# A change to a kernel

A Trainium2 kernel in Tile for eight cores. Each change is traced through the code before it is run; then its result is given, and at the end why.

## The inputs

From the reference program:

~~~python
D_MODEL = 1024
BATCH = 1
SEQ = 1024
DEPTH = 1
N_META = 16
D_CONV = D_MODEL
CONV_WIDTH = 31
N_HEADS = 8
HEAD_DIM = 128
N_KV_HEADS = 2
N_IDX_HEADS = 8
IDX_DIM = 64
TOPK_MAX = 256
D_FF = 2816
FFN_CONV_WIDTH = 3
ROPE_THETA = 10000.0
Q_BLOCK = 128
EPS = 1e-6
META_BONUS = 1e30
COLS = (
    2 * D_CONV,
    N_HEADS * HEAD_DIM,
    N_KV_HEADS * HEAD_DIM,
    N_KV_HEADS * HEAD_DIM,
    N_IDX_HEADS * IDX_DIM,
    IDX_DIM,
    N_IDX_HEADS,
    2 * D_MODEL,
)
D_IN_PROJ = sum(COLS)
kernel_name = "hybrid_conformer_dsa_gated_block"
_drawn_inputs = setup_float32
def setup_float32(seed: int = 0) -> dict:
    key = jax.random.key(0)
    ks = jax.random.split(key, 20)
    f32 = jnp.float32
    def nrm(k, shape, scale):
        return jax.random.normal(k, shape, f32) * scale
    def gain(k, shape):
        return 1.0 + 0.05 * jax.random.normal(k, shape, f32)
    return {
        "x": jax.random.normal(ks[0], (BATCH, SEQ, D_MODEL), f32),
        "meta_tokens": nrm(ks[1], (N_META, D_MODEL), 1.0),
        "mix_norm_g": gain(ks[2], (DEPTH, D_MODEL)),
        "w_in": nrm(ks[3], (DEPTH, D_MODEL, D_IN_PROJ), D_MODEL ** -0.5),
        "conv_ln_g": gain(ks[4], (DEPTH, D_CONV)),
        "conv_ln_b": nrm(ks[5], (DEPTH, D_CONV), 0.01),
        "conv_dw_w": nrm(ks[6], (DEPTH, CONV_WIDTH, D_CONV), CONV_WIDTH ** -0.5),
        "conv_dw_b": nrm(ks[7], (DEPTH, D_CONV), 0.01),
        "conv_pw_out": nrm(ks[8], (DEPTH, D_CONV, D_MODEL), D_CONV ** -0.5),
        "attn_w_o": nrm(ks[9], (DEPTH, N_HEADS * HEAD_DIM, D_MODEL), (N_HEADS * HEAD_DIM) ** -0.5),
        "w_merge_out": nrm(ks[10], (DEPTH, D_MODEL, D_MODEL), D_MODEL ** -0.5),
        "ffn_norm_g": gain(ks[11], (DEPTH, D_MODEL)),
        "ffn_up": nrm(ks[12], (DEPTH, D_MODEL, 2 * D_FF), D_MODEL ** -0.5),
        "ffn_dw_w": nrm(ks[13], (DEPTH, FFN_CONV_WIDTH, 2 * D_FF), FFN_CONV_WIDTH ** -0.5),
        "ffn_dw_b": nrm(ks[14], (DEPTH, 2 * D_FF), 0.01),
        "ffn_down": nrm(ks[15], (DEPTH, D_FF, D_MODEL), D_FF ** -0.5),
        "final_norm_g": gain(ks[16], (D_MODEL,)),
    }
def setup_float32(seed=0):
    import zlib
    import numpy as np
    out = dict(_drawn_inputs(seed))
    spreads = {}
    factors = {'conv_ln_g': 2.789, 'conv_ln_b': 8.0, 'conv_dw_b': 8.0, 'ffn_dw_b': 8.0}
    for name, (base, spread) in spreads.items():
        noise = np.random.default_rng([zlib.crc32(name.encode()), seed]).standard_normal(out[name].shape)
        drawn = base * np.exp(spread * noise) if base else spread * noise
        out[name] = __import__('jax').numpy.asarray(drawn.astype(out[name].dtype))
    for name, factor in factors.items():
        out[name] = (out[name] * factor).astype(out[name].dtype)
    return out
def setup_inputs():
    return {k: jnp.asarray(v).astype(jnp.bfloat16) for k, v in setup_float32(0).items()}
~~~

## The kernel

This version passes the check below. Parts that the changes do not touch are left out, as marked.

~~~python
import numpy as np
import ml_dtypes
from concourse import mybir
import concourse.bass as bass
AF = mybir.ActivationFunctionType
ALU = mybir.AluOpType
AX = mybir.AxisListType
F32 = mybir.dt.float32
BF = mybir.dt.bfloat16
GROUPS = [list(range(8))]
AXES = ("core_a", "core_b", "hbm")
D = 1024
S = 1024
NM = 16
DFF = 2816
EPS = 1e-6
NEG = -1e30
NB = 9
NW = 6
NE = 8
HEAT0 = 9
TOPK = 256
def input_shard_spec():
    return {
        "x": (None, AXES, None),
        "conv_dw_w": (None, None, AXES),
        "conv_dw_b": (None, AXES),
    }
def _bf(a):
    return np.ascontiguousarray(np.asarray(a, np.float32).astype(ml_dtypes.bfloat16))
# ... lines 31 to 50 left out
    cs = []
# ... lines 52 to 74 left out
    big = n > kk
# ... lines 76 to 82 left out
def kernel(tc, ins, outs):
    nc = tc.nc
    T = {k: nc.inline_tensor(v, name="tab_" + k) for k, v in _tables().items()}
    w_in = ins["w_in"][0]
    def kview(w):
        return w.rearrange("(k p) c -> p k c", p=128)
    from contextlib import ExitStack
    with ExitStack() as es:
        P = es.enter_context(tc.sbuf_pool(name="pers", bufs=1))
        W = es.enter_context(tc.sbuf_pool(name="wts", bufs=NW))
        PS = es.enter_context(tc.psum_pool(name="ps", bufs=1))
        es_e = ExitStack()
        E = es_e.enter_context(tc.sbuf_pool(name="early", bufs=1))
        L = es_e.enter_context(tc.sbuf_pool(name="late", bufs=1))
        def b1(dt=F32):
            return PS.tile([128, 512 if dt == F32 else 1024], dt, tag="b1", bufs=4, name="b1")
        def b2():
            return PS.tile([128, 1024], F32, tag="b2", bufs=2, name="b2")
        KEEP = {"mats", "ft", "dwT", "gfb", "ki_all", "kv_all", "hT_all", "ga_rx", "gb_rx", "c_rx", "hb_rx",
                "sTb", "h3", "fo", "fs", "warm", "sel", "hb_tx", "vA", "lnh", "xT", "kTm", "vm"}
        LATE = {"csq", "ls", "zc", "zT", "mb", "qT", "vb", "osb", "oT", "mix", "att", "ssq", "sT", "sg2", "rs", "lmeta",
                "qm", "ml", "m8", "mp", "mpT", "pm", "pmT"}
        def SYNC():
            return mybir.DependencyInfo(mybir.DependencyClass.Sync, mybir.DependencyReason.DATA)
        def follow(later, earlier):
            tc.add_manual_dep(later.ins, earlier.ins.name,
                              mybir.DependencyInfo(mybir.DependencyClass.NoSync, mybir.DependencyReason.DATA),
                              reason="issue order")
        def pt(shape, dt, name):
            return (P if name in KEEP else L if name in LATE else E).tile(shape, dt, name=name)
        mm = nc.tensor.matmul
        V, A, G = nc.vector, nc.scalar, nc.gpsimd
        ET = mybir.EngineType
        es_m = ExitStack()
        es_m.enter_context(tc.manual_schedule(engines={ET.PE, ET.SP, ET.Pool}))
        big = []
        def load(dst, src, lag=2, dep=None):
            i = nc.sync.dma_start(out=dst, in_=src)
            if len(big) >= lag:
                tc.add_manual_dep(i.ins, big[-lag].ins.name, SYNC(), reason="pace")
            if dep is not None:
                tc.add_manual_dep(i.ins, dep.ins.name, SYNC(), reason="order")
            big.append(i)
        def wtile(shape, pool=None, tag="w", bufs=None):
            t = (pool or W).tile([128, 4096], BF, tag=tag, name="w", **({"bufs": bufs} if bufs else {}))
            n = int(np.prod(shape[1:]))
            v = t[:, 0:n]
            if len(shape) == 3:
                return v.rearrange("p (a b) -> p a b", a=shape[1])
            return v.rearrange("p (a b c) -> p a b c", a=shape[1], b=shape[2])
        wi = kview(w_in)
        xo = pt([128, D], BF, "xo")
        xm = pt([16, D], BF, "xm")
        nc.sync.dma_start(out=xo[:], in_=ins["x"][0])
        w_qi = E.tile([128, 8, 584], BF, tag="bg", name="w_qi")
        nc.sync.dma_start(out=w_qi[:, :, 512:584], in_=wi[:, :, 4096:4168])
        for i in range(2):
            nc.sync.dma_start(out=w_qi[:, 4 * i:4 * i + 4, 0:512], in_=wi[:, 4 * i:4 * i + 4, 3584:4096])
        mats = pt([128, 6, 128], BF, "mats")
        A.dma_start(out=mats[:], in_=T["mats"][:, :, :])
        ident, rotq, roti, ones, rep = (mats[:, i, :] for i in range(5))
        delta = mats[:, 5, 0:32]
        ft = pt([128, 64], F32, "ft")
        A.dma_start(out=ft[:], in_=T["f"][:, :])
        pid_a = nc.scalar.partition_id()
        cs = pt([128, 4, 144], BF, "cs")
        A.dma_start(out=cs[:, :, 16:144], in_=T["cs"][:, :, bass.ds(pid_a * 128 + 16, 128)])
        vecA = pt([32, 128], BF, "vecA")
        vecG = pt([8, 128], BF, "vecG")
        vecB = pt([128, 2, 128], BF, "vecB")
        dummy = E.tile([128, 512], BF, tag="xs", bufs=2, name="dummy")
        V.memset(dummy[:], 0.5)
        qz = pt([128, 8, 128], BF, "qz")
        V.memset(qz[:], 0.0)
        def heat(n, w=512):
            ps = b1()
            for _ in range(n):
                mm(ps[:, 0:w], lhsT=dummy[:, 0:128], rhs=dummy[:, 0:w], start=True, stop=True)
        def rows(v):
            return v.flatten().rearrange("(r c) -> r c", c=128)
# ... lines 163 to 174 left out
        wk4 = E.tile([128, 512], BF, tag="sg", bufs=2, name="wk4")
        V.memset(wk4[0:36, :], 0.0)
        wk4 = wk4[:].rearrange("v (g p c) -> v g p c", g=4, p=4)
        brow = E.tile([128, 512], BF, tag="sa", bufs=2, name="brow")
        for p in range(4):
            nc.sync.dma_start(out=wk4[5 - p:36 - p, :, p, :],
                              in_=ins["conv_dw_w"][0].rearrange("k (g c) -> k g c", g=4))
        for p in range(4):
            nc.sync.dma_start(out=brow[0:1, :].rearrange("o (g p c) -> o g p c", g=4, p=4)[:, :, p, :],
                              in_=ins["conv_dw_b"][:, :].rearrange("o (g c) -> o g c", g=4))
        pid = nc.sync.partition_id()
        w_kv = wtile([128, 8, 512])
        w_tp = pt([128, 8, 4, 128], BF, "w_tp")
        TPC = (0, 1024, 4168, 5192)
        def load_tp(i, dep=None):
            load(w_tp[:, :, i, :], wi[:, :, bass.ds(pid * 128 + TPC[i], 128)], dep=dep)
        w_q = [wtile([128, 8, 512]) for _ in range(2)]
        ki_all = pt([128, 8, 128], BF, "ki_all")
        kv_all = pt([128, 8, 512], BF, "kv_all")
        hT_all = pt([128, 8, 8, 128], BF, "hT_all")
        ga_rx = pt([128, 8, 130], BF, "ga_rx")
        gb_rx = pt([128, 8, 130], BF, "gb_rx")
        c_rx = pt([128, 8, 130], BF, "c_rx")
        hb_rx = pt([128, 8, 2, 16], BF, "hb_rx")
        fa = hT_all[:].rearrange("p r k c -> p r (k c)")
        cc = es.enter_context(tc.collective(
            replica_groups=GROUPS,
            shared_outs=[ki_all[:], kv_all[:], hT_all[:], ga_rx[:], gb_rx[:], c_rx[:], hb_rx[:]],
            sems=9))
        incs = {}
        def send(i, dst, src, **kw):
            incs[i] = cc.remote_dma_broadcast_einops(dst, src, remote_sem=cc.sems[i], **kw)
        def recv(i, dst):
            cc.wait_inc(cc.sems[i], incs[i], acquire=[dst])
        warm = pt([128, 2], F32, "warm")
        V.memset(warm[:], 1.0)
        A.activation(warm[:, 0:1], warm[:, 1:2], AF.Abs_reciprocal_sqrt)
        vA = pt([128, 32], F32, "vA")
        hT = pt([128, 8, 144], BF, "hT")
        xT = pt([128, 8, 130], BF, "xT")
        ss = pt([128, 8], F32, "ss")
        junk = [E.tile([128, 1072], BF, tag="s2", bufs=4, name="junk")[:, 0:D] for _ in range(2)]
        hh = [E.tile([128, 1072], BF, tag="s2", bufs=4, name="hh")[:, 0:D] for _ in range(2)]
        A.activation(junk[0][:], xo[:], AF.Square, accum_out=ss[:, 0:1])
        A.activation(ss[:, 2:3], ss[:, 0:1], AF.Abs_reciprocal_sqrt, scale=1.0 / D, bias=ft[:, 28:29])
        V.tensor_scalar(hh[0][:], xo[:], ss[:, 2:3], None, ALU.mult)
        heat(HEAT0)
        tp = b1(BF)
        gmix = pt([128, 8], F32, "gmix")[:]
        nc.tensor.transpose(tp[:, 0:8], vecG[:], ident[0:8, 0:8])
        V.tensor_copy(gmix, tp[:, 0:8])
        for half in range(2):
            tp = b1(BF)
            for k in range(4):
                kk = 4 * half + k
                nc.tensor.transpose(tp[:, k * 128:k * 128 + 128], hh[0][:, kk * 128:kk * 128 + 128], ident)
            V.tensor_tensor(hT[:, 4 * half:4 * half + 4, 16:144], tp[:, 0:512].rearrange("p (k n) -> p k n", k=4),
                            gmix[:, 4 * half:4 * half + 4].unsqueeze(2).to_broadcast([128, 4, 128]), ALU.mult)
        hT_own = pt([128, 8, 128], BF, "hT_own")
        heat(2)
        def rope(ps, reps, fin):
            m = reps * 128
            xs = E.tile([128, 512], BF, tag="xs", bufs=2, name="xs")
            A.copy(xs[:, 0:m], ps)
            yield
            rp = b1()
            mm(rp[:, 0:m], lhsT=roti, rhs=xs[:, 0:m], start=True, stop=True)
            t1 = E.tile([128, 512], BF, tag="t1", bufs=2, name="t1")
            t2 = E.tile([128, 512], BF, tag="t2", bufs=2, name="t2")
            def v3(a):
                return a[:, 0:m].rearrange("p (r n) -> p r n", r=reps)
            cb = cs[:, 2, 16:144].unsqueeze(1).to_broadcast([128, reps, 128])
            sb = cs[:, 3, 16:144].unsqueeze(1).to_broadcast([128, reps, 128])
            V.tensor_tensor(v3(t1), v3(xs), cb, ALU.mult)
            V.tensor_tensor(v3(t2), v3(rp), sb, ALU.mult)
            yield fin(v3(t1), v3(t2))
        def rope_p(ps, n, w, c0, out):
            m = n * w
            xs = E.tile([128, 512], BF, tag="xs", bufs=2, name="xs")
            A.copy(xs[:, 0:m], ps)
            yield
            rp = b1()
            mm(rp[:, 0:m], lhsT=rotq, rhs=xs[:, 0:m], start=True, stop=True)
            t1 = E.tile([128, 512], BF, tag="t1", bufs=2, name="t1")
            t2 = E.tile([128, 512], BF, tag="t2", bufs=2, name="t2")
            A.copy(t2[:, 0:m], rp[:, 0:m])
            def v3(a):
                return a[:, 0:m].rearrange("p (r n) -> p r n", r=n)
            cb = cs[:, 0, c0:c0 + w].unsqueeze(1).to_broadcast([128, n, w])
            sb = cs[:, 1, c0:c0 + w].unsqueeze(1).to_broadcast([128, n, w])
            G.tensor_tensor(v3(t1), v3(xs), cb, ALU.mult)
            G.tensor_tensor(v3(t2), v3(t2), sb, ALU.mult)
            G.tensor_tensor(out, v3(t1), v3(t2), ALU.add)
            yield
        ki_own = pt([128, 128], BF, "ki_own")
        ps = b1()
        for k in range(8):
            for i in range(2):
                mm(ps[64 * i:64 * i + 64, 0:128], lhsT=w_qi[:, k, 512:576], rhs=hT[:, k, 16:144],
                   start=k == 0, stop=k == 7, skip_group_check=True)
        r_ki = rope(ps[:, 0:128], 1,
                    lambda a, b: V.tensor_tensor(ki_own[:].unsqueeze(1), a, b, ALU.add))
        next(r_ki)
        ps = b1()
        for t in range(4):
            for k in range(8):
                mm(ps[:, t * 128:t * 128 + 128], lhsT=w_qi[:, k, t * 128:t * 128 + 128], rhs=hT[:, k, 16:144],
                   start=k == 0, stop=k == 7)
            if t == 0:
                ki_done = next(r_ki)
                send(0, ki_all[:], ki_own[:], repeat="R p f -> S p R f")
                G.tensor_copy(hT_own[:], hT[:, :, 16:144])
                send(2, hT_all[:], hT_own[:], repeat="R p k f -> S p R k f")
        A.activation(junk[1][0:16, :], xm[:], AF.Square, accum_out=ss[0:16, 4:5])
        A.activation(ss[0:16, 6:7], ss[0:16, 4:5], AF.Abs_reciprocal_sqrt, scale=1.0 / D, bias=ft[0:16, 28:29])
        V.tensor_scalar(hh[1][0:16, :], xm[:], ss[0:16, 6:7], None, ALU.mult)
        def qfin(a, b):
            for i in range(2):
                V.tensor_tensor(qz[64 * i:64 * i + 64, i:8:2, :], a[64 * i:64 * i + 64], b[64 * i:64 * i + 64], ALU.add)
        r_qi = rope(ps[:], 4, qfin)
        next(r_qi)
        widx = pt([128, 8], F32, "widx")
        pw_ = b1()
        for k in range(8):
            mm(pw_[:, 0:8], lhsT=hT[:, k, 16:144], rhs=w_qi[:, k, 576:584], start=k == 0, stop=k == 7)
        tp = b1(BF)
        nc.tensor.transpose(tp[:, 0:32], vecA[:], ident[0:32, 0:32])
        next(r_qi)
        V.tensor_copy(widx[:], pw_[:, 0:8])
        V.tensor_copy(vA[:], tp[:, 0:32])
        dgw = pt([128, 8, 128], BF, "dgw")
        for h in range(8):
            V.tensor_scalar(dgw[:, h, :], ident, widx[:, h:h + 1], None, ALU.mult)
        gffn = vA[:, 8:16]
        lnh = pt([128, 16], F32, "lnh")
        V.tensor_scalar(lnh[:], vA[:, 16:32], 0.5, None, ALU.mult)
        tp = b1(BF)
        for g in range(4):
            nc.tensor.transpose(tp[:, 36 * g:36 * g + 36], wk4[0:36, g, :, :].rearrange("v p c -> v (p c)"),
                                ident[0:36, 0:36])
        w4 = pt([128, 4, 36], BF, "w4")
        V.tensor_scalar(w4[:], tp[:, 0:144].rearrange("p (g v) -> p g v", g=4), 0.5, None, ALU.mult)
        Dg = E.tile([128, 8, 584], BF, tag="bg", name="Dg")[:].rearrange("p a b -> p (a b)")[:, 0:4 * 36 * 32]
        Dg = Dg.rearrange("p (g v c) -> p g v c", g=4, v=36)
        def build_D(g):
            G.tensor_tensor(Dg[:, g], w4[:, g, :].unsqueeze(2).to_broadcast([128, 36, 32]),
                            delta.unsqueeze(1).to_broadcast([128, 36, 32]), ALU.mult)
        tp = b1(BF)
        for k in range(8):
            nc.tensor.transpose(tp[:, k * 128:k * 128 + 128], xo[:, k * 128:k * 128 + 128], ident)
        A.copy(xT[:, :, 2:130], tp[:].rearrange("p (k n) -> p k n", k=8))
        tp = b1(BF)
        for k in range(8):
            nc.tensor.transpose(tp[:, k * 16:k * 16 + 16], hh[1][0:16, k * 128:k * 128 + 128], ident[0:16, 0:16])
        V.tensor_tensor(hT[:, :, 0:16], tp[:, 0:128].rearrange("p (k n) -> p k n", k=8),
                        gmix.unsqueeze(2).to_broadcast([128, 8, 16]), ALU.mult)
        tp = b1(BF)
# ... lines 332 to 336 left out
        for i in range(2):
            nc.tensor.transpose(tp[:, 88 * i:88 * i + 88], vecB[0:88, i, :], ident[0:88, 0:88])
        A.copy(dwT[:], tp[:, 0:176])
        cm = pt([128, 1024], BF, "cm")
        nc.sync.dma_start(out=cm[:], in_=T["cm"][:, bass.ds(1024 - pid * 128, 1024)])
        rowt = pt([128, 16], F32, "rowt")
        nc.sync.dma_start(out=rowt[:], in_=T["row"][:, bass.ds(pid, 1), :].rearrange("p a b -> p (a b)"))
        vis = L.tile([128, 1024], BF, tag="pe", bufs=2, name="vis")
        load(w_kv, wi[:, :, 3072:3584], dep=ki_done)
        load_tp(1)
        load_tp(0)
        load_tp(2)
        load_tp(3)
        for i in range(2):
            load(w_q[i], wi[:, :, 2048 + 512 * i:2560 + 512 * i])
        G.tensor_scalar(vis[:], cm[:], -1.0, None, ALU.is_ge)
        build_D(0)
        recv(0, ki_all[:])
        acc = b2()
        rr = {}
        def dots(h):
            r = rr[h] = E.tile([128, 1072], BF, tag="s2", bufs=4, name="relu")[:, 0:1024]
            for i in range(2):
                dp = b1()
                mm(dp[:], lhsT=qz[:, h, :], rhs=ki_all[:, 4 * i:4 * i + 4, :], start=True, stop=True)
                if i == 0:
                    A.activation(r[:, 0:512], dp[:], AF.Relu)
                else:
                    V.tensor_scalar(r[:, 512:1024], dp[:], 0.0, None, ALU.max)
        def wsum(h):
            for i in range(2):
                mm(acc[:, 512 * i:512 * i + 512], lhsT=dgw[:, h, :], rhs=rr[h][:, 512 * i:512 * i + 512],
                   start=h == 0, stop=h == 7)
        for g in range(1, 4):
            build_D(g)
        dots(0)
        for h in range(1, 8):
            dots(h)
            wsum(h - 1)
        wsum(7)
        kv_own = pt([128, 512], BF, "kv_own")
        kTm = pt([128, 2, 16], BF, "kTm")
        kfull = pt([128, 2, 144], BF, "kfull")
        ps = b1()
        for g in range(2):
            for k in range(8):
                mm(ps[:, g * 144:g * 144 + 144], lhsT=w_kv[:, k, g * 128:g * 128 + 128], rhs=hT[:, k, :],
                   start=k == 0, stop=k == 7)
        r_k = rope_p(ps[:, 0:288], 2, 144, 0, kfull[:])
        next(r_k)
        ps2 = b1()
        for k in range(8):
            mm(ps2[:, 0:256], lhsT=hT[:, k, 16:144], rhs=w_kv[:, k, 256:512], start=k == 0, stop=k == 7)
        next(r_k)
        A.copy(kv_own[:, 256:512], ps2[:, 0:256])
        G.tensor_copy(kv_own[:, 0:256].rearrange("p (g n) -> p g n", g=2), kfull[:, :, 16:144])
        vm = pt([16, 256], BF, "vm")
        ps = b1()
        for k in range(8):
            mm(ps[0:16, 0:256], lhsT=hT[:, k, 0:16], rhs=w_kv[:, k, 256:512], start=k == 0, stop=k == 7)
        A.copy(vm[:], ps[0:16, 0:256])
        send(1, kv_all[:], kv_own[:], repeat="R p f -> S p R f")
        G.tensor_copy(kTm[:], kfull[:, :, 0:16])
        vb = pt([64, 8, 128], BF, "vb")
        vx = pt([64, 256], BF, "vx")
        ps = b1()
        mm(ps[0:64, 0:256], lhsT=rep[0:16, 0:64], rhs=vm[:], start=True, stop=True)
        A.copy(vx[:], ps[0:64, 0:256])
        recv(2, hT_all[:])
        sc = pt([128, 1024], F32, "sc")
        sz = L.tile([128, 1024], F32, tag="lm", bufs=2, name="sz")
        jk = L.tile([128, 1024], BF, tag="pT", bufs=2, name="jk")
# ... lines 409 to 411 left out
        K = float(TOPK - NM)
# ... lines 413 to 435 left out
        V.max(out=v8[:], in_=sz[:])
# ... lines 437 to 441 left out
        Xp = E.tile([128, 1072], BF, tag="s2", bufs=4, name="Xp")[:].rearrange("p (g t) -> p g t", g=4)
        G.memset(Xp[:, :, 0:8], 0.0)
        def tp_mm(i, blk):
            ps = b1()
            if blk < 2:
                for k in range(8):
                    mm(ps[:], lhsT=w_tp[:, k, i, :], rhs=hT_all[:, 4 * blk:4 * blk + 4, k, :], start=k == 0, stop=k == 7)
                return ps
            for k in range(8):
                mm(ps[:, 0:16], lhsT=w_tp[:, k, i, :], rhs=hT[:, k, 0:16], start=k == 0, stop=k == 7)
            return ps
        for blk in (2, 0, 1):
# ... lines 454 to 456 left out
            sg = E.tile([128, 512], BF, tag="sg", bufs=2, name="sg")
            A.activation(sg[:, 0:n], pg[:, 0:n], AF.Tanh, scale=0.5)
            pa = tp_mm(0, blk)
            sa = E.tile([128, 512], BF, tag="sa", bufs=2, name="sa")
            A.copy(sa[:, 0:n], pa[:, 0:n])
            A.activation(sg[:, 0:n], sg[:, 0:n], AF.Copy, bias=1.0)
            G.tensor_tensor(hc[:, c0:c0 + n], sa[:, 0:n], sg[:, 0:n], ALU.mult)
        def shift_in(g, p, eng):
            (A.copy if eng is A else eng.tensor_copy)(
                Xp[32 * p:32 * p + 32, g, 8:268],
                hc[32 * g:32 * g + 32, :].rearrange("c (t p) -> c p t", p=4)[:, p, :])
        qT = pt([128, 8, 130], BF, "qT")
        pend = None
        for (h0, n) in ((0, 3), (3, 3), (6, 2)):
            if h0 == 3:
                for g in range(4):
                    for p in range(4):
                        shift_in(g, p, G if p < 2 else A)
            ps = b1()
            for i in range(n):
                h = h0 + i
                for k in range(8):
                    mm(ps[:, 130 * i:130 * i + 130], lhsT=w_q[h // 4][:, k, (h % 4) * 128:(h % 4) * 128 + 128],
                       rhs=hT[:, k, 14:144], start=k == 0, stop=k == 7)
            if pend:
                next(pend)
            pend = rope_p(ps[:, 0:130 * n], n, 130, 14, qT[:, h0:h0 + n, :])
            next(pend)
        recv(1, kv_all[:])
        def load2(w):
            r = []
            for i in range(2):
                t = wtile([128, 8, 512])
                load(t, kview(w)[:, :, 512 * i:512 * i + 512])
                r.append(t)
            return r
        w_pw = load2(ins["conv_pw_out"][0])
        w_o = load2(ins["attn_w_o"][0])
        w_mg = load2(ins["w_merge_out"][0])
        gfb = pt([128, D], BF, "gfb")
        nc.sync.dma_start(out=gfb[:], in_=ins["final_norm_g"][:].partition_broadcast(128))
        sel = pt([128, 16], BF, "sel")
        nc.sync.dma_start(out=sel[:], in_=T["sel"][:, bass.ds(pid, 1), :].rearrange("p a b -> p (a b)"))
        next(pend)
        c_s = 128.0 ** -0.5
        lmeta = pt([128, 8, 16], F32, "lmeta")
        att = pt([128, 8, 8], F32, "att")
        mmax, mxx, nb, ssum, msum, rinv = (att[:, i, :] for i in range(6))
        oT = pt([128, 8, 130], BF, "oT")
        def special():
            ps = b1()
            for h in range(8):
                mm(ps[:, 16 * h:16 * h + 16], lhsT=qT[:, h, 2:130], rhs=kTm[:, h // 4, :], start=True, stop=True)
            A.activation(lmeta[:], ps[:, 0:128].rearrange("p (h m) -> p h m", h=8), AF.Copy, scale=-c_s)
            V.tensor_reduce(mmax, lmeta[:], AX.X, ALU.min)
            ps = b1()
            qm = pt([128, 16], BF, "qm")
            A.copy(qm[:].rearrange("p (h q) -> p h q", h=8), qT[:, :, 0:2])
            for g in range(2):
                mm(ps[0:8, 16 * g:16 * g + 16], lhsT=qm[:, 8 * g:8 * g + 8], rhs=kTm[:, g, :], start=True, stop=True)
            ml = pt([8, 2, 16], F32, "ml")
            V.tensor_tensor(ml[:], ps[0:8, 0:32].rearrange("p (g m) -> p g m", g=2),
                            ft[0:8, 32:64].rearrange("p (g m) -> p g m", g=2), ALU.add)
            m8 = pt([8, 4], F32, "m8")
            V.tensor_reduce(m8[:, 0:2], ml[:], AX.X, ALU.max)
# ... lines 522 to 539 left out
        spc = special()
        csq = L.tile([128, 8, 130], BF, tag="sq", name="csq")
        ls = pt([128, 4, 130], F32, "ls")
        lb = pt([128, 2, 130], BF, "lb")
        zc = L.tile([128, 8, 130], BF, tag="zo", name="zc")
        zT = pt([128, 8, 130], BF, "zT")
        def ln_stats():
            A.activation(csq[:], c_rx[:], AF.Square)
            st = b1()
            for k in range(8):
                mm(st[:, 0:130], lhsT=ones, rhs=c_rx[:, k, :], start=k == 0, stop=k == 7)
            for k in range(8):
                mm(st[:, 256:386], lhsT=ones, rhs=csq[:, k, :], start=k == 0, stop=k == 7)
            A.activation(ls[:, 0, :], st[:, 0:130], AF.Copy, scale=1.0 / D)
            A.activation(ls[:, 2, :], st[:, 256:386], AF.Copy, scale=1.0 / D)
            G.tensor_tensor(ls[:, 1, :], ls[:, 0, :], ls[:, 0, :], ALU.mult)
            G.tensor_tensor(ls[:, 1, :], ls[:, 2, :], ls[:, 1, :], ALU.subtract)
            G.tensor_scalar(ls[:, 1, :], ls[:, 1, :], 0.0, None, ALU.max)
            return A.activation(ls[:, 3, :], ls[:, 1, :], AF.Abs_reciprocal_sqrt, bias=ft[:, 28:29])
        def ln_apply():
            G.tensor_tensor(zc[:], c_rx[:], ls[:, 0, :].unsqueeze(1).to_broadcast([128, 8, 130]), ALU.subtract)
            G.tensor_tensor(zc[:], zc[:], ls[:, 3, :].unsqueeze(1).to_broadcast([128, 8, 130]), ALU.mult)
        def ln_affine():
            for k in range(8):
                G.tensor_scalar(zc[:, k, :], zc[:, k, :], lnh[:, k:k + 1], lnh[:, 8 + k:9 + k], ALU.mult, ALU.add)
        def ln_tanh():
            A.activation(zT[:], zc[:], AF.Tanh)
            G.tensor_tensor(zT[:], zT[:], zc[:], ALU.mult)
        def ln_sum():
            V.tensor_tensor(zT[:], zT[:], zc[:], ALU.add)
        c_tx = pt([128, 8, 130], BF, "c_tx")
        def window(src, c0, w):
            v = src[:, c0:c0 + 1]
            return bass.AP(tensor=v.tensor, offset=v.offset, ap=[list(v.ap[0]), [32, 8], [1, w]])
        def shift_out(g, r, src, eng):
            q = 3 - r
            n = 33 if q >= 2 else 32
            c0 = 3 if q >= 2 else 4
            d0 = q - 2 if q >= 2 else q + 2
            (A.copy if eng is A else eng.tensor_copy)(
                c_tx[32 * g:32 * g + 32, :, d0:d0 + 4 * n - 3:4], window(src[32 * r:32 * r + 32, :], c0, n))
        for g in range(4):
            ps = b1()
            if g == 2:
                next(spc)
            mm(ps[:, 0:260], lhsT=brow[0:1, 128 * g:128 * g + 128], rhs=ones[0:1, 0:1].to_broadcast([1, 260]),
               start=True, stop=False)
            for t in range(9):
                mm(ps[:, 0:260], lhsT=Dg[:, g, 32 - 4 * t:36 - 4 * t, :].rearrange("p v c -> p (v c)"),
# ... lines 589 to 592 left out
            else:
                cev = E.tile([128, 512], BF, tag="t1", bufs=2, name="cev")
# ... lines 595 to 602 left out
        def proj_T(w, rhs, fn, groups=((0, 3), (3, 3), (6, 2))):
            for (n0, n) in groups:
                ps = b1()
                for i in range(n):
                    c = n0 + i
                    for k in range(8):
                        mm(ps[:, 130 * i:130 * i + 130], lhsT=w[c // 4][:, k, (c % 4) * 128:(c % 4) * 128 + 128],
                           rhs=rhs[:, k, :], start=k == 0, stop=k == 7)
                fn(n0, n, ps[:, 0:130 * n].rearrange("p (r n) -> p r n", r=n))
                yield
        mix = pt([128, 8, 130], BF, "mix")
        g_tx = [pt([128, 8, 130], BF, "g_tx%d" % i) for i in range(2)]
        def gate(i, blk):
            pg = tp_mm(2 + i, blk)
            if blk < 2:
                A.activation(g_tx[i][:, 4 * blk:4 * blk + 4, 2:130],
                             pg[:].rearrange("p (r n) -> p r n", r=4), AF.Tanh, scale=0.5)
            else:
                A.activation(g_tx[i][:, :, 0:2], pg[:, 14:16].unsqueeze(1).to_broadcast([128, 8, 2]), AF.Tanh,
                             scale=0.5)
        for blk in (2, 0, 1):
            gate(0, blk)
        next(spc)
        send(3, ga_rx[:], g_tx[0][:], rearrange="R p S c -> S p R c")
        recv(4, c_rx[:])
        ln_done = ln_stats()
        osb = L.tile([128, 8, 130], BF, tag="sq", name="osb")
        O = [b1() for _ in range(2)]
        lps, pes, pTs, lms = {}, {}, {}, {}
        def logits(h):
            lp = lps[h] = b2()
            for i in range(2):
                mm(lp[:, 512 * i:512 * i + 512], lhsT=qT[:, h, 2:130],
                   rhs=kv_all[:, 4 * i:4 * i + 4, 128 * (h // 4):128 * (h // 4) + 128], start=True, stop=True)
        def ttr(h):
            lm = lms[h] = L.tile([128, 1024], F32, tag="lm", bufs=2, name="lm")
            V.tensor_tensor_reduce(lm[:], lps[h][:], mb[:], -c_s, mmax[:, h:h + 1], ALU.add, ALU.min, mxx[:, h:h + 1])
        def expo(h):
            pe = pes[h] = L.tile([128, 1024], BF, tag="pe", bufs=2, name="pe")
            A.activation(pe[:], lms[h][:], AF.Exp, bias=mxx[:, h:h + 1], scale=-1.0, accum_out=ssum[:, h:h + 1])
        def flip(h):
            tp = b1(BF)
            for k in range(8):
                nc.tensor.transpose(tp[:, 128 * k:128 * k + 128], pes[h][:, 128 * k:128 * k + 128], ident)
            pTs[h] = L.tile([128, 1024], BF, tag="pT", bufs=2, name="pT")
            (A.copy if h in (1, 4, 7) else V.tensor_copy)(pTs[h][:], tp[:])
        def av(h):
            g = h // 4
            for k in range(8):
                mm(O[g][:, 128 * (h % 4):128 * (h % 4) + 128], lhsT=pTs[h][:, 128 * k:128 * k + 128],
                   rhs=kv_all[:, k, 256 + 128 * g:384 + 128 * g],
                   start=(k == 0 and h % 4 == 0), stop=False, skip_group_check=True)
        pm = pt([128, 8, 16], BF, "pm")
        pmT = pt([64, 2, 128], BF, "pmT")
        def fin_a(g):
            h0, h1 = 4 * g, 4 * g + 4
            V.tensor_tensor(lmeta[:, h0:h1, :], lmeta[:, h0:h1, :],
                            mxx[:, h0:h1].unsqueeze(2).to_broadcast([128, 4, 16]), ALU.subtract)
            A.activation(pm[:, h0:h1, :], lmeta[:, h0:h1, :], AF.Exp, scale=-1.0)
        def fin_a2(g):
            h0, h1 = 4 * g, 4 * g + 4
            V.tensor_reduce(msum[:, h0:h1], pm[:, h0:h1, :], AX.X, ALU.add)
            V.tensor_tensor(msum[:, h0:h1], msum[:, h0:h1], ssum[:, h0:h1], ALU.add)
            V.reciprocal(rinv[:, h0:h1], msum[:, h0:h1])
        def fin_b(g):
            tp = b1(BF)
            nc.tensor.transpose(tp[0:64, 0:128], pm[:, 4 * g:4 * g + 4, :].rearrange("p h m -> p (h m)"), ident)
            V.tensor_copy(pmT[:, g, :], tp[0:64, 0:128])
        def fin_c(g):
            mm(O[g][:], lhsT=pmT[:, g, :], rhs=vb[:, 4 * g:4 * g + 4, :], start=False, stop=True, skip_group_check=True)
            V.tensor_tensor(osb[:, 4 * g:4 * g + 4, 0:128], O[g][:].rearrange("p (h d) -> p h d", h=4),
                            rinv[:, 4 * g:4 * g + 4].unsqueeze(2).to_broadcast([128, 4, 128]), ALU.mult)
        def fin_d(g):
            tp = b1(BF)
            for h in range(4):
                nc.tensor.transpose(tp[:, 128 * h:128 * h + 128], osb[:, 4 * g + h, 0:128], ident)
            V.tensor_copy(oT[:, 4 * g:4 * g + 4, 2:130], tp[:, 0:512].rearrange("p (h n) -> p h n", h=4))
        es_m.close()
        es_m.enter_context(tc.manual_schedule(engines={ET.PE, ET.SP, ET.Pool, ET.Activation, ET.DVE}))
        ln_apply()
        recv(3, ga_rx[:])
        ln_affine()
        logits(0)
        logits(1)
        gate(1, 2)
        ttr(0)
        expo(0)
        ttr(1)
        gate(1, 0)
        expo(1)
        for h in range(8):
            if h < 6:
                logits(h + 2)
                ttr(h + 2)
            if h == 1:
                gate(1, 1)
                send(8, gb_rx[:], g_tx[1][:], rearrange="R p S c -> S p R c")
            flip(h)
            if h < 6:
                expo(h + 2)
            if h:
                av(h - 1)
            if h == 0:
                next(spc)
            if h == 2:
                fin_a(0)
# ... lines 709 to 731 left out
        def mixb(n0, n, ps):
            t = L.tile([128, 3, 130], BF, tag="mb3", bufs=2, name="mb3")
            V.scalar_tensor_tensor(t[:, 0:n, :], gb_rx[:, n0:n0 + n, :], 1.0, ps, ALU.add, ALU.mult)
            V.tensor_tensor(mix[:, n0:n0 + n, :], mix[:, n0:n0 + n, :], t[:, 0:n, :], ALU.add)
# ... lines 736 to 739 left out
        ssq = L.tile([128, 8, 130], BF, tag="sq", name="ssq")
        rs = pt([128, 2, 130], F32, "rs")
        sg2 = pt([128, 8, 130], BF, "sg2")
        def resid(n0, n, ps):
            V.scalar_tensor_tensor(sT[:, n0:n0 + n, :], ps, 0.5, xT[:, n0:n0 + n, :], ALU.mult, ALU.add)
            A.activation(ssq[:, n0:n0 + n, :], sT[:, n0:n0 + n, :], AF.Square)
            G.tensor_copy(sTb[:, n0:n0 + n, :], sT[:, n0:n0 + n, :])
            V.tensor_tensor(sg2[:, n0:n0 + n, :], sT[:, n0:n0 + n, :],
                            gffn[:, n0:n0 + n].unsqueeze(2).to_broadcast([128, n, 130]), ALU.mult)
# ... lines 749 to 767 left out
        FP = es.enter_context(tc.sbuf_pool(name="ffn", bufs=1, reuse_waits="tile"))
# ... lines 769 to 772 left out
        def fslot(shape, i):
            if i < NE or i >= NE + NW:
                return wtile(shape, FP, "f%d" % i, 1)
            return wtile(shape)
# ... lines 777 to 793 left out
        hsel = K2.tile([128, 16, 16], F32, name="hsel")
        hh2 = K2.tile([128, 16], F32, name="hh2")
        F = b2()
# ... lines 797 to 801 left out
        def up_mm(u, c0, c1):
            c, j = divmod(u, 2)
            if u not in ups:
                ups[u] = b1()
            for i in range(2):
                for k in range(8):
                    mm(ups[u][:, 130 * i + c0:130 * i + c1], lhsT=wu[c][:, k, i, 128 * j:128 * j + 128],
                       rhs=h3[:, k, c0:c1], start=k == 0, stop=k == 7)
        def evac(u):
            ps = ups[u]
            y = ys[u] = [K2.tile([128, 128], F32, tag="y%d" % i, bufs=4, name="y%d" % i) for i in range(2)]
# ... lines 813 to 822 left out
        def glu(u, eng):
            y = ys[u]
            A.activation(y[0][:], y[0][:], AF.Silu)
            gg[u] = K2.tile([128, 128], BF, tag="gg", bufs=4, name="gg")
            eng.tensor_tensor(gg[u][:], y[0][:], y[1][:], ALU.mult)
        def down(u):
            c, j = divmod(u, 2)
            for i in range(2):
                mm(F[:, 512 * i:512 * i + 512], lhsT=gg[u][:], rhs=wd[c][:, j, 512 * i:512 * i + 512],
                   start=False, stop=u == 21, skip_group_check=True)
# ... lines 833 to 850 left out
        junk = K2.tile([128, D], BF, tag="junk", name="junk")
# ... lines 852 to 865 left out
~~~

## The check

Each version is built for the chip and then run in the instruction-level simulator with its race detector on. The run must end, and the outputs must be finite and agree with the reference within bounds. A version can fail by a data race, a semaphore race, a deadlock, NaN or inf, wrong values, a read of memory that it has not written, or a refusal by the build. The simulator fills memory that was never written with NaN and refuses most reads of bytes that still belong to an earlier tile. Tile gives a tile its slot at its first write; tiles of one tag take their slots in the order in which the code first writes them, while other ready work may be reordered; a deadlock over slots is found when the kernel is built. The race detector takes semaphore waits and drains, with what follows from them, as order. Queue order serves between TensorE's matmuls and transposes, except in the row-tile case below; on another engine it does not order a compute instruction's write after an earlier compute instruction's read, whatever the distance. It also counts as data races, when nothing orders them, two engines on one PSUM bank and 32-partition quadrant, reads included; two matmuls from different row tiles of one tiling mode into one bank and quadrant; and two Pool instructions in which different Q7 cores both read or both write the same 16 partitions, the cores being counted from each operand's start partition. A wait on an engine's compute instruction covers its earlier compute instructions. Most reads of SBUF or PSUM bytes last written under another tensor's name are refused, padding included.

## Change 1, to the kernel above

~~~diff
--- before.py
+++ after.py
@@ -18,7 +18,7 @@
 NB = 9
 NW = 6
 NE = 8
-HEAT0 = 9
+HEAT0 = 10
 TOPK = 256
 def input_shard_spec():
     return {
@@ -134,19 +134,22 @@
         xo = pt([128, D], BF, "xo")
         xm = pt([16, D], BF, "xm")
         nc.sync.dma_start(out=xo[:], in_=ins["x"][0])
+        warm = pt([128, 2], F32, "warm")
+        V.memset(warm[:], 1.0)
+        A.activation(warm[:, 0:1], warm[:, 1:2], AF.Abs_reciprocal_sqrt)
         w_qi = E.tile([128, 8, 584], BF, tag="bg", name="w_qi")
         nc.sync.dma_start(out=w_qi[:, :, 512:584], in_=wi[:, :, 4096:4168])
-        for i in range(2):
-            nc.sync.dma_start(out=w_qi[:, 4 * i:4 * i + 4, 0:512], in_=wi[:, 4 * i:4 * i + 4, 3584:4096])
         mats = pt([128, 6, 128], BF, "mats")
         A.dma_start(out=mats[:], in_=T["mats"][:, :, :])
         ident, rotq, roti, ones, rep = (mats[:, i, :] for i in range(5))
         delta = mats[:, 5, 0:32]
         ft = pt([128, 64], F32, "ft")
         A.dma_start(out=ft[:], in_=T["f"][:, :])
-        pid_a = nc.scalar.partition_id()
+        nc.sync.dma_start(out=w_qi[:, 0:4, 0:512], in_=wi[:, 0:4, 3584:4096])
+        nc.sync.dma_start(out=w_qi[:, 4:8, 0:512], in_=wi[:, 4:8, 3584:4096])
+        pid = nc.sync.partition_id()
         cs = pt([128, 4, 144], BF, "cs")
-        A.dma_start(out=cs[:, :, 16:144], in_=T["cs"][:, :, bass.ds(pid_a * 128 + 16, 128)])
+        nc.sync.dma_start(out=cs[:, :, 16:144], in_=T["cs"][:, :, bass.ds(pid * 128 + 16, 128)])
         vecA = pt([32, 128], BF, "vecA")
         vecG = pt([8, 128], BF, "vecG")
         vecB = pt([128, 2, 128], BF, "vecB")
@@ -182,8 +185,8 @@
         for p in range(4):
             nc.sync.dma_start(out=brow[0:1, :].rearrange("o (g p c) -> o g p c", g=4, p=4)[:, :, p, :],
                               in_=ins["conv_dw_b"][:, :].rearrange("o (g c) -> o g c", g=4))
-        pid = nc.sync.partition_id()
         w_kv = wtile([128, 8, 512])
+        load(w_kv[:, 0:4, :], wi[:, 0:4, 3072:3584])
         w_tp = pt([128, 8, 4, 128], BF, "w_tp")
         TPC = (0, 1024, 4168, 5192)
         def load_tp(i, dep=None):
@@ -206,9 +209,6 @@
             incs[i] = cc.remote_dma_broadcast_einops(dst, src, remote_sem=cc.sems[i], **kw)
         def recv(i, dst):
             cc.wait_inc(cc.sems[i], incs[i], acquire=[dst])
-        warm = pt([128, 2], F32, "warm")
-        V.memset(warm[:], 1.0)
-        A.activation(warm[:, 0:1], warm[:, 1:2], AF.Abs_reciprocal_sqrt)
         vA = pt([128, 32], F32, "vA")
         hT = pt([128, 8, 144], BF, "hT")
         xT = pt([128, 8, 130], BF, "xT")
@@ -223,6 +223,7 @@
         gmix = pt([128, 8], F32, "gmix")[:]
         nc.tensor.transpose(tp[:, 0:8], vecG[:], ident[0:8, 0:8])
         V.tensor_copy(gmix, tp[:, 0:8])
+        heat(1)
         for half in range(2):
             tp = b1(BF)
             for k in range(4):
@@ -232,15 +233,16 @@
                             gmix[:, 4 * half:4 * half + 4].unsqueeze(2).to_broadcast([128, 4, 128]), ALU.mult)
         hT_own = pt([128, 8, 128], BF, "hT_own")
         heat(2)
+        r_last = [None]
         def rope(ps, reps, fin):
             m = reps * 128
             xs = E.tile([128, 512], BF, tag="xs", bufs=2, name="xs")
-            A.copy(xs[:, 0:m], ps)
+            r_last[0] = A.copy(xs[:, 0:m], ps)
             yield
             rp = b1()
             mm(rp[:, 0:m], lhsT=roti, rhs=xs[:, 0:m], start=True, stop=True)
             t1 = E.tile([128, 512], BF, tag="t1", bufs=2, name="t1")
-            t2 = E.tile([128, 512], BF, tag="t2", bufs=2, name="t2")
+            t2 = E.tile([128, 512], BF, tag="t2", bufs=3, name="t2")
             def v3(a):
                 return a[:, 0:m].rearrange("p (r n) -> p r n", r=reps)
             cb = cs[:, 2, 16:144].unsqueeze(1).to_broadcast([128, reps, 128])
@@ -250,21 +252,20 @@
             yield fin(v3(t1), v3(t2))
         def rope_p(ps, n, w, c0, out):
             m = n * w
-            xs = E.tile([128, 512], BF, tag="xs", bufs=2, name="xs")
-            A.copy(xs[:, 0:m], ps)
+            def v3(a):
+                return a[:, 0:m].rearrange("p (r n) -> p r n", r=n)
+            A.copy(out, v3(ps))
             yield
             rp = b1()
-            mm(rp[:, 0:m], lhsT=rotq, rhs=xs[:, 0:m], start=True, stop=True)
-            t1 = E.tile([128, 512], BF, tag="t1", bufs=2, name="t1")
-            t2 = E.tile([128, 512], BF, tag="t2", bufs=2, name="t2")
+            mm(rp[:, 0:m], lhsT=rotq, rhs=out.rearrange("p r n -> p (r n)"), start=True, stop=True)
+            t2 = E.tile([128, 512], BF, tag="t2", bufs=3, name="t2")
             A.copy(t2[:, 0:m], rp[:, 0:m])
-            def v3(a):
-                return a[:, 0:m].rearrange("p (r n) -> p r n", r=n)
             cb = cs[:, 0, c0:c0 + w].unsqueeze(1).to_broadcast([128, n, w])
             sb = cs[:, 1, c0:c0 + w].unsqueeze(1).to_broadcast([128, n, w])
-            G.tensor_tensor(v3(t1), v3(xs), cb, ALU.mult)
+            yield
+            G.tensor_tensor(out, out, cb, ALU.mult)
             G.tensor_tensor(v3(t2), v3(t2), sb, ALU.mult)
-            G.tensor_tensor(out, v3(t1), v3(t2), ALU.add)
+            G.tensor_tensor(out, out, v3(t2), ALU.add)
             yield
         ki_own = pt([128, 128], BF, "ki_own")
         ps = b1()
@@ -275,31 +276,35 @@
         r_ki = rope(ps[:, 0:128], 1,
                     lambda a, b: V.tensor_tensor(ki_own[:].unsqueeze(1), a, b, ALU.add))
         next(r_ki)
-        ps = b1()
-        for t in range(4):
-            for k in range(8):
-                mm(ps[:, t * 128:t * 128 + 128], lhsT=w_qi[:, k, t * 128:t * 128 + 128], rhs=hT[:, k, 16:144],
-                   start=k == 0, stop=k == 7)
-            if t == 0:
-                ki_done = next(r_ki)
-                send(0, ki_all[:], ki_own[:], repeat="R p f -> S p R f")
-                G.tensor_copy(hT_own[:], hT[:, :, 16:144])
-                send(2, hT_all[:], hT_own[:], repeat="R p k f -> S p R k f")
-        A.activation(junk[1][0:16, :], xm[:], AF.Square, accum_out=ss[0:16, 4:5])
-        A.activation(ss[0:16, 6:7], ss[0:16, 4:5], AF.Abs_reciprocal_sqrt, scale=1.0 / D, bias=ft[0:16, 28:29])
-        V.tensor_scalar(hh[1][0:16, :], xm[:], ss[0:16, 6:7], None, ALU.mult)
-        def qfin(a, b):
-            for i in range(2):
-                V.tensor_tensor(qz[64 * i:64 * i + 64, i:8:2, :], a[64 * i:64 * i + 64], b[64 * i:64 * i + 64], ALU.add)
-        r_qi = rope(ps[:], 4, qfin)
-        next(r_qi)
+        def qfin(t0):
+            def f(a, b):
+                for i in range(2):
+                    V.tensor_tensor(qz[64 * i:64 * i + 64, 2 * t0 + i:2 * t0 + 4:2, :], a[64 * i:64 * i + 64],
+                                    b[64 * i:64 * i + 64], ALU.add)
+            return f
+        r_qi = []
+        for t0 in (0, 2):
+            ps = b1()
+            for t in range(2):
+                for k in range(8):
+                    mm(ps[:, t * 128:t * 128 + 128], lhsT=w_qi[:, k, (t0 + t) * 128:(t0 + t) * 128 + 128],
+                       rhs=hT[:, k, 16:144], start=k == 0, stop=k == 7)
+                if t0 + t == 0:
+                    ki_done = next(r_ki)
+                    send(0, ki_all[:], ki_own[:], repeat="R p f -> S p R f")
+                    G.tensor_copy(hT_own[:], hT[:, :, 16:144])
+            r = rope(ps[:, 0:256], 2, qfin(t0))
+            next(r)
+            r_qi.append(r)
+            if t0 == 2:
+                next(r_qi[0])
         widx = pt([128, 8], F32, "widx")
         pw_ = b1()
         for k in range(8):
             mm(pw_[:, 0:8], lhsT=hT[:, k, 16:144], rhs=w_qi[:, k, 576:584], start=k == 0, stop=k == 7)
         tp = b1(BF)
         nc.tensor.transpose(tp[:, 0:32], vecA[:], ident[0:32, 0:32])
-        next(r_qi)
+        next(r_qi[1])
         V.tensor_copy(widx[:], pw_[:, 0:8])
         V.tensor_copy(vA[:], tp[:, 0:32])
         dgw = pt([128, 8, 128], BF, "dgw")
@@ -319,6 +324,10 @@
         def build_D(g):
             G.tensor_tensor(Dg[:, g], w4[:, g, :].unsqueeze(2).to_broadcast([128, 36, 32]),
                             delta.unsqueeze(1).to_broadcast([128, 36, 32]), ALU.mult)
+        sq_m = A.activation(junk[1][0:16, :], xm[:], AF.Square, accum_out=ss[0:16, 4:5])
+        A.activation(ss[0:16, 6:7], ss[0:16, 4:5], AF.Abs_reciprocal_sqrt, scale=1.0 / D, bias=ft[0:16, 28:29])
+        V.tensor_scalar(hh[1][0:16, :], xm[:], ss[0:16, 6:7], None, ALU.mult)
+        follow(sq_m, r_last[0])
         tp = b1(BF)
         for k in range(8):
             nc.tensor.transpose(tp[:, k * 128:k * 128 + 128], xo[:, k * 128:k * 128 + 128], ident)
@@ -342,16 +351,19 @@
         rowt = pt([128, 16], F32, "rowt")
         nc.sync.dma_start(out=rowt[:], in_=T["row"][:, bass.ds(pid, 1), :].rearrange("p a b -> p (a b)"))
         vis = L.tile([128, 1024], BF, tag="pe", bufs=2, name="vis")
-        load(w_kv, wi[:, :, 3072:3584], dep=ki_done)
-        load_tp(1)
-        load_tp(0)
-        load_tp(2)
-        load_tp(3)
+        load(w_kv[:, 4:8, :], wi[:, 4:8, 3072:3584], dep=ki_done)
         for i in range(2):
-            load(w_q[i], wi[:, :, 2048 + 512 * i:2560 + 512 * i])
+            for k in range(2):
+                load(w_q[i][:, 4 * k:4 * k + 4, :], wi[:, 4 * k:4 * k + 4, 2048 + 512 * i:2560 + 512 * i])
+        hold = big[-2]
+        for i in (1, 0, 2, 3):
+            load_tp(i)
+        recv(0, ki_all[:])
         G.tensor_scalar(vis[:], cm[:], -1.0, None, ALU.is_ge)
         build_D(0)
-        recv(0, ki_all[:])
+        send(2, hT_all[:], hT_own[:], repeat="R p k f -> S p R k f")
+        for g in range(1, 4):
+            build_D(g)
         acc = b2()
         rr = {}
         def dots(h):
@@ -367,8 +379,6 @@
             for i in range(2):
                 mm(acc[:, 512 * i:512 * i + 512], lhsT=dgw[:, h, :], rhs=rr[h][:, 512 * i:512 * i + 512],
                    start=h == 0, stop=h == 7)
-        for g in range(1, 4):
-            build_D(g)
         dots(0)
         for h in range(1, 8):
             dots(h)
@@ -389,19 +399,36 @@
             mm(ps2[:, 0:256], lhsT=hT[:, k, 16:144], rhs=w_kv[:, k, 256:512], start=k == 0, stop=k == 7)
         next(r_k)
         A.copy(kv_own[:, 256:512], ps2[:, 0:256])
-        G.tensor_copy(kv_own[:, 0:256].rearrange("p (g n) -> p g n", g=2), kfull[:, :, 16:144])
+        next(r_k)
         vm = pt([16, 256], BF, "vm")
         ps = b1()
         for k in range(8):
             mm(ps[0:16, 0:256], lhsT=hT[:, k, 0:16], rhs=w_kv[:, k, 256:512], start=k == 0, stop=k == 7)
         A.copy(vm[:], ps[0:16, 0:256])
+        G.tensor_copy(kv_own[:, 0:256].rearrange("p (g n) -> p g n", g=2), kfull[:, :, 16:144])
         send(1, kv_all[:], kv_own[:], repeat="R p f -> S p R f")
         G.tensor_copy(kTm[:], kfull[:, :, 0:16])
+        qT = pt([128, 8, 130], BF, "qT")
+        pend = []
+        for (h0, n) in ((0, 3), (3, 3), (6, 2)):
+            ps = b1()
+            for i in range(n):
+                h = h0 + i
+                for k in range(8):
+                    mm(ps[:, 130 * i:130 * i + 130], lhsT=w_q[h // 4][:, k, (h % 4) * 128:(h % 4) * 128 + 128],
+                       rhs=hT[:, k, 14:144], start=k == 0, stop=k == 7)
+            if pend:
+                next(pend[-1])
+            pend.append(rope_p(ps[:, 0:130 * n], n, 130, 14, qT[:, h0:h0 + n, :]))
+            next(pend[-1])
         vb = pt([64, 8, 128], BF, "vb")
         vx = pt([64, 256], BF, "vx")
         ps = b1()
         mm(ps[0:64, 0:256], lhsT=rep[0:16, 0:64], rhs=vm[:], start=True, stop=True)
         A.copy(vx[:], ps[0:64, 0:256])
+        next(pend[2])
+        next(pend[0])
+        next(pend[1])
         recv(2, hT_all[:])
         sc = pt([128, 1024], F32, "sc")
         sz = L.tile([128, 1024], F32, tag="lm", bufs=2, name="sz")
@@ -461,27 +488,15 @@
             A.copy(sa[:, 0:n], pa[:, 0:n])
             A.activation(sg[:, 0:n], sg[:, 0:n], AF.Copy, bias=1.0)
             G.tensor_tensor(hc[:, c0:c0 + n], sa[:, 0:n], sg[:, 0:n], ALU.mult)
+            if blk == 0:
+                next(pend[2])
         def shift_in(g, p, eng):
             (A.copy if eng is A else eng.tensor_copy)(
                 Xp[32 * p:32 * p + 32, g, 8:268],
                 hc[32 * g:32 * g + 32, :].rearrange("c (t p) -> c p t", p=4)[:, p, :])
-        qT = pt([128, 8, 130], BF, "qT")
-        pend = None
-        for (h0, n) in ((0, 3), (3, 3), (6, 2)):
-            if h0 == 3:
-                for g in range(4):
-                    for p in range(4):
-                        shift_in(g, p, G if p < 2 else A)
-            ps = b1()
-            for i in range(n):
-                h = h0 + i
-                for k in range(8):
-                    mm(ps[:, 130 * i:130 * i + 130], lhsT=w_q[h // 4][:, k, (h % 4) * 128:(h % 4) * 128 + 128],
-                       rhs=hT[:, k, 14:144], start=k == 0, stop=k == 7)
-            if pend:
-                next(pend)
-            pend = rope_p(ps[:, 0:130 * n], n, 130, 14, qT[:, h0:h0 + n, :])
-            next(pend)
+        for g in range(4):
+            for p in range(4):
+                shift_in(g, p, G if p < 2 else A)
         recv(1, kv_all[:])
         def load2(w):
             r = []
@@ -497,7 +512,6 @@
         nc.sync.dma_start(out=gfb[:], in_=ins["final_norm_g"][:].partition_broadcast(128))
         sel = pt([128, 16], BF, "sel")
         nc.sync.dma_start(out=sel[:], in_=T["sel"][:, bass.ds(pid, 1), :].rearrange("p a b -> p (a b)"))
-        next(pend)
         c_s = 128.0 ** -0.5
         lmeta = pt([128, 8, 16], F32, "lmeta")
         att = pt([128, 8, 8], F32, "att")
@@ -509,6 +523,7 @@
                 mm(ps[:, 16 * h:16 * h + 16], lhsT=qT[:, h, 2:130], rhs=kTm[:, h // 4, :], start=True, stop=True)
             A.activation(lmeta[:], ps[:, 0:128].rearrange("p (h m) -> p h m", h=8), AF.Copy, scale=-c_s)
             V.tensor_reduce(mmax, lmeta[:], AX.X, ALU.min)
+            yield
             ps = b1()
             qm = pt([128, 16], BF, "qm")
             A.copy(qm[:].rearrange("p (h q) -> p h q", h=8), qT[:, :, 0:2])
@@ -578,10 +593,20 @@
             d0 = q - 2 if q >= 2 else q + 2
             (A.copy if eng is A else eng.tensor_copy)(
                 c_tx[32 * g:32 * g + 32, :, d0:d0 + 4 * n - 3:4], window(src[32 * r:32 * r + 32, :], c0, n))
+        g_tx = [pt([128, 8, 130], BF, "g_tx%d" % i) for i in range(2)]
+        def gate(i, blk):
+            pg = tp_mm(2 + i, blk)
+            if blk < 2:
+                A.activation(g_tx[i][:, 4 * blk:4 * blk + 4, 2:130],
+                             pg[:].rearrange("p (r n) -> p r n", r=4), AF.Tanh, scale=0.5)
+            else:
+                A.activation(g_tx[i][:, :, 0:2], pg[:, 14:16].unsqueeze(1).to_broadcast([128, 8, 2]), AF.Tanh,
+                             scale=0.5)
+        for blk in (2, 0, 1):
+            gate(0, blk)
+        send(3, ga_rx[:], g_tx[0][:], rearrange="R p S c -> S p R c")
         for g in range(4):
             ps = b1()
-            if g == 2:
-                next(spc)
             mm(ps[:, 0:260], lhsT=brow[0:1, 128 * g:128 * g + 128], rhs=ones[0:1, 0:1].to_broadcast([1, 260]),
                start=True, stop=False)
             for t in range(9):
@@ -611,21 +636,7 @@
                 fn(n0, n, ps[:, 0:130 * n].rearrange("p (r n) -> p r n", r=n))
                 yield
         mix = pt([128, 8, 130], BF, "mix")
-        g_tx = [pt([128, 8, 130], BF, "g_tx%d" % i) for i in range(2)]
-        def gate(i, blk):
-            pg = tp_mm(2 + i, blk)
-            if blk < 2:
-                A.activation(g_tx[i][:, 4 * blk:4 * blk + 4, 2:130],
-                             pg[:].rearrange("p (r n) -> p r n", r=4), AF.Tanh, scale=0.5)
-            else:
-                A.activation(g_tx[i][:, :, 0:2], pg[:, 14:16].unsqueeze(1).to_broadcast([128, 8, 2]), AF.Tanh,
-                             scale=0.5)
-        for blk in (2, 0, 1):
-            gate(0, blk)
         next(spc)
-        send(3, ga_rx[:], g_tx[0][:], rearrange="R p S c -> S p R c")
-        recv(4, c_rx[:])
-        ln_done = ln_stats()
         osb = L.tile([128, 8, 130], BF, tag="sq", name="osb")
         O = [b1() for _ in range(2)]
         lps, pes, pTs, lms = {}, {}, {}, {}
@@ -679,17 +690,20 @@
             V.tensor_copy(oT[:, 4 * g:4 * g + 4, 2:130], tp[:, 0:512].rearrange("p (h n) -> p h n", h=4))
         es_m.close()
         es_m.enter_context(tc.manual_schedule(engines={ET.PE, ET.SP, ET.Pool, ET.Activation, ET.DVE}))
-        ln_apply()
         recv(3, ga_rx[:])
-        ln_affine()
+        recv(4, c_rx[:])
         logits(0)
         logits(1)
         gate(1, 2)
         ttr(0)
+        next(spc)
         expo(0)
         ttr(1)
         gate(1, 0)
+        ln_done = ln_stats()
         expo(1)
+        ln_apply()
+        ln_affine()
         for h in range(8):
             if h < 6:
                 logits(h + 2)
@@ -702,7 +716,7 @@
                 expo(h + 2)
             if h:
                 av(h - 1)
-            if h == 0:
+            if h < 2:
                 next(spc)
             if h == 2:
                 fin_a(0)
~~~

### Trace

1. The hunks, in order.
 - `HEAT0` 9 to 10.
 - `warm` (memset and table warm-up) moves up. The `w_qi` loads go after `mats`/`ft`. `cs` moves from the ACT queue to SP, and `pid` is taken earlier, replacing `pid_a`.
 - `w_kv[:, 0:4]` is loaded early.
 - The old `warm` is removed, and `heat(1)` is added (one `b1` bank).
 - `rope`: `r_last` is recorded, tag `t2` goes to 3 bufs.
 - `rope_p`: works in place in `out`, no `xs`/`t1`, three yields.
 - Index queries: two ropes of two tiles, `qfin(t0)`. `send(2)` leaves here.
 - The `xm` norm moves later, with `follow`.
 - Weight loads are reordered and split. `recv(0)` now precedes `vis`, `build_D`, `send(2)`.
 - `kfull`/`kv_own` get a third `next`. The `qT` projection moves before `recv(2)`, and `shift_in` follows the conv-input loop.
 - `special` gains a yield. `gate(0)`/`send(3)` move ahead of the conv, and `recv(4)`, `ln_stats`, `ln_apply` and `ln_affine` move into the attention section.

2. Setup. Does anything read `warm`, `pid` or `cs` before it exists? `V.memset(warm[:], 1.0)` stands before the activation that reads column 1. `pid = nc.sync.partition_id()` now precedes every printed use: `cs`, `load_tp`, `cm`, `rowt`, `sel`. `pid_a` has no printed use left, and lines 163 to 174 are not shown. `cs[:, :, 16:144]` is still written under the same name; the writer of columns 0:16 is among those lines. On SP, `cs` precedes the load with `dep=ki_done`, so SP's wait on `ki_done` cannot hold back something `ki_done` needs. Closed for the printed lines.

3. `heat(1)` and `b1`, four banks. The heat tile has only PE writers. The `gmix` tile's reader, `V.tensor_copy(gmix, tp[:, 0:8])`, stands before it. Matmuls and transposes on PE keep queue order, so nothing here holds a bank for a later instruction.

4. Weight loads. `big` is empty at `load(w_kv[:, 0:4, :], ...)`, so there is no pacing. At the second half `len(big)` is 1, so only `ki_done` is added. The four `w_q` halves then pace on the entry two back, then four `load_tp`. All targets point backwards. Tag `w` first writes: `w_kv`, `w_q[0]`, `w_q[1]`, `w_pw` twice, `w_o[0]` fill six slots. `w_o[1]` waits for the `w_kv` readers, `w_mg` for the `w_q` readers, all emitted before. `hold` has no printed reader. No cycle.

5. Index ropes and tag `xs` (2 bufs). First writes: `dummy`, `ki`, `qi0`, `qi1`. Is there a slot for `qi1`, whose copy precedes `next(r_qi[0])`, which holds the readers of `qi0`? `dummy` is last read by the printed `heat(2)`, and the readers of `ki` are emitted in `ki_done = next(r_ki)`. Two slots are then free for `qi0` and `qi1`. A `heat` call in left-out lines would keep `dummy` alive; none is printed. Tag `t1` in the index ropes: `ki`, `qi0`, `qi1`, each read before the next rope's second stage ends.

6. `qfin` indices. For `t0` = 0: `i` = 0 gives 0:4:2, heads 0 and 2; `i` = 1 gives 1 and 3. For `t0` = 2: 4:8:2 gives 4 and 6, then 5 and 7. `a[64*i:64*i+64]` is [64, 2, 128], which matches; both inputs and the output start at partition 0 or 64 together. The columns of `w_qi` are `(t0+t)*128`, up to 512. All eight heads are covered.

7. `rope_p` in place. Could Pool overwrite `out` before the rotation matmul has read it? The order is `A.copy(out, v3(ps))`, `mm(... rhs=out.rearrange(...))`, then Pool's `G.tensor_tensor(out, out, cb, ALU.mult)`. This is a write after a read of the same tile, and semaphores are made for it. The rearranged rows are dense: `kfull[:]` is 2 × 144 = 288, and `qT[:, h0:h0+n, :]` is n × 130, at most 390. Pool touches only SBUF, since `t2` was copied out of PSUM by ACT. The rounding matches the old form: the product was bf16 in `t1` and is bf16 in `out`.

8. Yield counts. `r_k`: three `next` calls, the third before `G.tensor_copy(kv_own[:, 0:256]...)` and before `kTm`, so both read finished keys. `pend[0]`: started, second stage in the trip for `h0` = 3, third at `next(pend[0])`. `pend[1]`: the same, one trip later. `pend[2]`: started, `next(pend[2])` before `recv(2)`, and the third at `blk == 0`. Each has three yields, so none ends early. `t2` slots: `k`, `q0`, `q1` are three; `q2` takes the one from `k`, whose Pool reads were emitted in the third `next(r_k)`. With two bufs `q2` would have waited for reads of `q0` emitted after it; `bufs=3` is what removes that.

9. The `xm` norm. `follow(sq_m, r_last[0])` ties an ACT instruction to the second query copy, an earlier ACT instruction. Tag `s2` first writes remain `junk[0]`, `hh[0]`, `junk[1]`, `hh[1]`, then the relu tiles. `hh[1]` is written before its transposes, and `hT[:, :, 0:16]` before the `kfull` matmul. Sound.

10. Exchanges. On every core `send(0)` stands before `recv(0)`, `send(2)` after it, `send(1)` next, then `recv(2)`. Does any core wait for something its peer issues only after the same wait? No: each receive has its send earlier in the common program. `send(3)` follows the three `gate(0, blk)`; `recv(3)` and `recv(4)` follow the conv. Where send 4 is issued is left out, but the old `recv(4)` also stood after that loop and nothing moved across it. The semaphore indices are unchanged.

11. `special`. The old calls were three: at `g == 2`, before `send(3)`, and at `h == 0`. The new ones are before `osb`, after `ttr(0)`, at `h` = 0 and at `h` = 1: four, for one added yield. `mmax` is made in the first segment, and `ttr(0)`, its first reader, comes later. The rest of the body is partly left out. `O[0]` is first written by `av(0)` at `h` = 1, so the fourth segment has three banks beside it; the printed `flip` and `gate` tiles are evacuated at once.

12. `ln_stats` under manual order. ACT: `expo(0)`, the tanh of `gate(1, 0)`, square, two copies, reciprocal root, `expo(1)`. The root waits for Pool's `ls[:, 1, :]`, which comes after `recv(4)` and depends on PE's `st`. PE's `st` comes after `gate(1, 0)` and needs `csq`. All engines follow one program order, so a cycle would need a slot freed later. `csq` is first written before `osb` under tag `sq`, and its readers are done in `ln_stats`. `lm`, `pe` and `b2`: `ttr(2)` needs `expo(0)`, `logits(2)` needs `ttr(0)`, both emitted earlier. `ln_apply` follows the root, and `send(8)` stands after `ln_affine`. No stall found.

13. Space. The only growth is `t2`, 1024 bytes per partition. The printed tiles of `pers`, `wts`, `early` and `late` come to roughly 205 to 210 KiB, near the 208 KiB the Trainium skill calls usable, but `mb`, `fo`, `fs` and other shapes are left out, so the total cannot be formed. This remains a real possibility of refusal that no printed line settles.

14. Weighing. No printed line yields a race, a stale read or a cycle. The open points are the extra KiB and the two `xs` slots. The riskiest new access is Pool's in-place product on `out` after PE read it; the line that closes it is `mm(rp[:, 0:m], lhsT=rotq, rhs=out...)`, emitted first on a tracked tile. The forecast is a pass.

Verdict before the run: it passes the check (chance of passing: 75 in 100).

### Result

The version passed the check.

## Why change 1 passed

A near version read memory that it had not written, or went out of bounds:

~~~text
concourse.bass_interp.WorkerFailure: Worker process crashed during simulation: 1 (exit code 1), 2 (exit code 1), 3 (exit code 1), 4 (exit code 1), 5 (exit code 1), 6 (exit code 1), 7 (exit code 1), 8 (exit code 1)
Worker 1 raised RuntimeError: Attempt to read data for sbuf tensor oT_779 (id: 105) accessed memory that's partially uninitialized
(The other workers' errors are in this exception's `raised`, and on stderr.)
~~~

From that version to this one:

~~~diff
--- before.py
+++ after.py
@@ -717,5 +717,5 @@
             if h:
                 av(h - 1)
-            if h == 0:
+            if h < 2:
                 next(spc)
             if h == 2:
~~~

The easiest place to break was the generator `special()`. The change adds one bare `yield` after `V.tensor_reduce(mmax, ...)`, so its body needs one more `next(spc)` to reach its end.

Before, three calls drove it: at `g == 2`, before `send(3, ...)`, and at `h == 0`. Now `next(spc)` stands before `osb` and after `ttr(0)`, and `if h < 2:` supplies two more, four in all.

The near version differs only in `if h == 0:`, which gives three. Its run stopped with `oT_779` "partially uninitialized". `fin_d` writes only `oT[:, 4 * g:4 * g + 4, 2:130]`. Columns 0 and 1, the meta queries, must therefore come from another writer. The one line that differs only adds a `next(spc)`, so that writer is in the segment of `special` which the fourth call drives. Its lines are left out; without the call they were never traced. A later read of `oT`, whose line is left out, then met columns that nothing had written.

The deciding rule comes from the code: a Python generator emits only the instructions up to the yield it has been driven to. The check's message shows the consequence. The two early calls are also placed soundly: `mmax` is written in the first segment, before `ttr(0)` reads it.

On a chip. No chip run of this version is shown, and a pass in the simulator leaves that open.

The trace in hindsight. The forecast was right. Step 11 decided it: four calls "for one added yield". It did not say that a missing call leaves columns 0:2 of `oT` unwritten, and with the body partly left out it rested on a count of calls. Step 14 named the in-place Pool product as the riskiest access; the near run points to `spc`.

Step 10 is false in "nothing moved across it": the `gate(0, blk)` loop and `send(3, ...)` moved from after the convolution loop to before it.

Step 13 is false in "roughly 205 to 210 KiB": the tiles of those four pools with printed shapes sum to about 192 KiB. The full total rests on unseen shapes, as the step says.

Step 1 is inexact in "The `w_qi` loads go after `mats`/`ft`": the two loads of columns 0:512 do, but the load of columns 512:584 stays before them.

The pass settles the open doubts about space and the two `xs` slots.

To carry over. When a change adds a yield to a generator that emits instructions, count its `next` calls through the last segment, and check which columns only that segment writes.
